# HGRN2 mixer: the third decay level's block scores move from the VectorE mask-and-add to ScalarE copies

A Trainium2 kernel in raw Bass, reviewed for correctness before it was run.

## The reference

~~~python
import jax, jax.numpy as jnp
from jax import lax
import numpy as np
D_MODEL = 1024
BATCH = 1
SEQ = 512
DEPTH = 1
MEM_LEN = 256
ATT_HEADS = 16
ATT_KV_HEADS = 4
ATT_HEAD_DIM = 64
WINDOW = 128
HG_HEADS = 8
HG_DK = 128
HG_DV = D_MODEL // HG_HEADS
HG_CHUNK = 64
X_HEADS = 4
X_HEAD_DIM = D_MODEL // X_HEADS
N_GROUPS = 4
EXPERTS_PER_GROUP = 8
N_EXPERTS = N_GROUPS * EXPERTS_PER_GROUP
TOP_K = 2
EXPERT_FF = 512
EPS = 1e-6
NEG_BIG = -1e30
F_FLOOR = 1e-30
ATT_Q = ATT_HEADS * ATT_HEAD_DIM
ATT_KV = ATT_KV_HEADS * ATT_HEAD_DIM
HG_K = HG_HEADS * HG_DK
HG_V = HG_HEADS * HG_DV
IN_WIDTHS = (ATT_Q, ATT_KV, ATT_KV, HG_K, HG_K, HG_V, HG_V, D_MODEL, D_MODEL)
P_IN = ATT_Q + 2 * ATT_KV + 2 * HG_K + 2 * HG_V + 2 * D_MODEL
kernel_name = "hybrid_swa_sink_hgrn2_gated_merge_hier_moe"
def rms_norm(x, g):
    xf = x.astype(jnp.float32)
    y = xf * lax.rsqrt(jnp.mean(xf * xf, axis=-1, keepdims=True) + EPS)
    return (y * g.astype(jnp.float32)).astype(x.dtype)
def sliding_window_attention(q, k, v, sinks):
    B, S = q.shape[0], q.shape[1]
    nb = S // WINDOW
    G = ATT_HEADS // ATT_KV_HEADS
    f32 = jnp.float32
    qb = q.reshape(B, nb, WINDOW, ATT_KV_HEADS, G, ATT_HEAD_DIM).astype(f32)
    kb = k.reshape(B, nb, WINDOW, ATT_KV_HEADS, ATT_HEAD_DIM).astype(f32)
    vb = v.reshape(B, nb, WINDOW, ATT_KV_HEADS, ATT_HEAD_DIM).astype(f32)
    def with_prev(t):
        prev = jnp.pad(t[:, :-1], ((0, 0), (1, 0), (0, 0), (0, 0), (0, 0)))
        return jnp.concatenate([prev, t], axis=2)
    kk, vv = with_prev(kb), with_prev(vb)
    s = jnp.einsum('bnqhgd,bnshd->bnhgqs', qb, kk) * (ATT_HEAD_DIM ** -0.5)
    qi = jnp.arange(WINDOW)[:, None]
    kj = jnp.arange(2 * WINDOW)[None, :]
    dist = qi + WINDOW - kj
    blk = jnp.arange(nb)[:, None, None]
    valid = (dist >= 0) & (dist < WINDOW) & ((blk > 0) | (kj >= WINDOW))
    s = jnp.where(valid[None, :, None, None], s, NEG_BIG)
    sink = sinks.astype(f32).reshape(ATT_KV_HEADS, G)[None, None, :, :, None, None]
    m = jnp.maximum(jnp.max(s, axis=-1, keepdims=True), sink)
    p = jnp.where(valid[None, :, None, None], jnp.exp(s - m), 0.0)
    denom = jnp.sum(p, axis=-1, keepdims=True) + jnp.exp(sink - m)
    o = jnp.einsum('bnhgqs,bnshd->bnqhgd', p / denom, vv)
    return o.reshape(B, S, ATT_Q)
def hgrn2_chunkwise(q, k, logf, v):
    B, S = q.shape[0], q.shape[1]
    nc = S // HG_CHUNK
    def to_chunks(t):
        return t.reshape(B, nc, HG_CHUNK, HG_HEADS, t.shape[-1]).transpose(1, 0, 3, 2, 4)
    causal = jnp.tril(jnp.ones((HG_CHUNK, HG_CHUNK), dtype=bool))
    def step(state, xs):
        qc, kc, gc, vc = xs
        b = jnp.cumsum(gc, axis=2)
        o_inter = jnp.einsum('bhtk,bhkv->bhtv', qc * jnp.exp(b), state)
        diff = b[:, :, :, None, :] - b[:, :, None, :, :]
        decay = jnp.where(causal[:, :, None], jnp.exp(jnp.minimum(diff, 0.0)), 0.0)
        a = jnp.einsum('bhtk,bhtsk,bhsk->bhts', qc, decay, kc)
        o_intra = jnp.einsum('bhts,bhsv->bhtv', a, vc)
        b_last = b[:, :, -1:, :]
        new_state = (jnp.exp(b_last[:, :, 0, :])[..., None] * state
                     + jnp.einsum('bhsk,bhsv->bhkv', kc * jnp.exp(jnp.minimum(b_last - b, 0.0)), vc))
        return new_state, o_inter + o_intra
    s0 = jnp.zeros((B, HG_HEADS, HG_DK, HG_DV), jnp.float32)
    _, o = lax.scan(step, s0, (to_chunks(q), to_chunks(k), to_chunks(logf), to_chunks(v)))
    return o.transpose(1, 0, 3, 2, 4).reshape(B, S, HG_HEADS, HG_DV)
def cross_attention(h, memn, w_q, w_kv, w_o):
    B, S = h.shape[0], h.shape[1]
    q = (h @ w_q).reshape(B, S, X_HEADS, X_HEAD_DIM)
    k, v = jnp.split(memn @ w_kv, 2, axis=-1)
    k = k.reshape(B, -1, X_HEADS, X_HEAD_DIM)
    v = v.reshape(B, -1, X_HEADS, X_HEAD_DIM)
    s = jnp.einsum('bqhd,bmhd->bhqm', q, k).astype(jnp.float32) * (X_HEAD_DIM ** -0.5)
    p = jax.nn.softmax(s, axis=-1)
    o = jnp.einsum('bhqm,bmhd->bqhd', p, v.astype(jnp.float32)).reshape(B, S, D_MODEL)
    return o.astype(h.dtype) @ w_o
def hierarchical_moe(h, w_router, b_router, w_gate_up, w_down):
    B, S, D = h.shape
    t = h.reshape(B * S, D)
    logits = (t @ w_router + b_router).astype(jnp.float32)
    g_prob = jax.nn.softmax(logits[:, :N_GROUPS], axis=-1)
    e_logits = logits[:, N_GROUPS:].reshape(-1, N_GROUPS, EXPERTS_PER_GROUP)
    g_top, g_idx = lax.top_k(g_prob, 1)
    e_in = jnp.take_along_axis(e_logits, g_idx[:, :, None], axis=1)[:, 0]
    e_top, e_idx = lax.top_k(e_in, TOP_K)
    e_w = jax.nn.softmax(e_top, axis=-1) * g_top
    eid = g_idx * EXPERTS_PER_GROUP + e_idx
    combine = jnp.sum(jax.nn.one_hot(eid, N_EXPERTS, dtype=jnp.float32) * e_w[..., None], axis=1)
    out = jnp.zeros((B * S, D), jnp.float32)
    for e in range(N_EXPERTS):
        gate, up = jnp.split(t @ w_gate_up[e], 2, axis=-1)
        y = (jax.nn.silu(gate) * up) @ w_down[e]
        out = out + combine[:, e:e + 1] * y.astype(jnp.float32)
    return out.astype(h.dtype).reshape(B, S, D)
def setup_inputs(seed: int = 0) -> dict:
    key = jax.random.key(seed)
    ks = jax.random.split(key, 20)
    n = jax.random.normal
    D = D_MODEL
    return {
        "x": n(ks[0], (BATCH, SEQ, D), jnp.float32),
        "mem": n(ks[1], (BATCH, MEM_LEN, D), jnp.float32),
        "mix_norm": 1.0 + 0.05 * n(ks[2], (DEPTH, D), jnp.float32),
        "w_in": n(ks[3], (DEPTH, D, P_IN), jnp.float32) * D ** -0.5,
        "b_in": 0.02 * n(ks[4], (DEPTH, P_IN), jnp.float32),
        "attn_sinks": 0.5 * n(ks[5], (DEPTH, ATT_HEADS), jnp.float32),
        "hg_lb_logits": 0.5 * n(ks[6], (DEPTH, HG_K), jnp.float32),
        "hg_out_norm": 1.0 + 0.05 * n(ks[7], (DEPTH, HG_DV), jnp.float32),
        "w_out": n(ks[8], (DEPTH, D, D), jnp.float32) * D ** -0.5,
        "cross_norm": 1.0 + 0.05 * n(ks[9], (DEPTH, D), jnp.float32),
        "mem_norm": 1.0 + 0.05 * n(ks[10], (D,), jnp.float32),
        "w_cq": n(ks[11], (DEPTH, D, D), jnp.float32) * D ** -0.5,
        "w_ckv": n(ks[12], (DEPTH, D, 2 * D), jnp.float32) * D ** -0.5,
        "w_co": n(ks[13], (DEPTH, D, D), jnp.float32) * D ** -0.5,
        "ffn_norm": 1.0 + 0.05 * n(ks[14], (DEPTH, D), jnp.float32),
        "w_router": n(ks[15], (DEPTH, D, N_GROUPS + N_EXPERTS), jnp.float32) * D ** -0.5,
        "b_router": 0.01 * n(ks[16], (DEPTH, N_GROUPS + N_EXPERTS), jnp.float32),
        "w_gate_up": n(ks[17], (DEPTH, N_EXPERTS, D, 2 * EXPERT_FF), jnp.float32) * D ** -0.5,
        "w_down": n(ks[18], (DEPTH, N_EXPERTS, EXPERT_FF, D), jnp.float32) * EXPERT_FF ** -0.5,
        "final_norm": 1.0 + 0.05 * n(ks[19], (D,), jnp.float32),
    }
def reference(x, mem, mix_norm, w_in, b_in, attn_sinks, hg_lb_logits, hg_out_norm, w_out,
              cross_norm, mem_norm, w_cq, w_ckv, w_co, ffn_norm, w_router, b_router,
              w_gate_up, w_down, final_norm):
    B, S = x.shape[0], x.shape[1]
    f32 = jnp.float32
    offs = [sum(IN_WIDTHS[:i + 1]) for i in range(len(IN_WIDTHS) - 1)]
    lb_soft = jax.nn.softmax(hg_lb_logits.astype(f32), axis=0)
    lb_all = jnp.cumsum(lb_soft, axis=0) - lb_soft[0]
    memn = rms_norm(mem, mem_norm)
    for l in range(DEPTH):
        h = rms_norm(x, mix_norm[l])
        proj = h @ w_in[l] + b_in[l]
        q_a, k_a, v_a, q_h, f_h, i_h, og_h, g_a, g_h = jnp.split(proj, offs, axis=-1)
        att = sliding_window_attention(
            q_a.reshape(B, S, ATT_HEADS, ATT_HEAD_DIM),
            k_a.reshape(B, S, ATT_KV_HEADS, ATT_HEAD_DIM),
            v_a.reshape(B, S, ATT_KV_HEADS, ATT_HEAD_DIM),
            attn_sinks[l])
        lb = lb_all[l].reshape(HG_HEADS, HG_DK)
        fpre = f_h.astype(f32).reshape(B, S, HG_HEADS, HG_DK)
        f_gate = lb + (1.0 - lb) * jax.nn.sigmoid(fpre)
        logf = jnp.log(jnp.maximum(f_gate, F_FLOOR))
        k_h = (1.0 - lb) * jax.nn.sigmoid(-fpre)
        qh = jax.nn.silu(q_h.astype(f32)).reshape(B, S, HG_HEADS, HG_DK)
        vh = i_h.astype(f32).reshape(B, S, HG_HEADS, HG_DV)
        o_h = hgrn2_chunkwise(qh, k_h, logf, vh)
        hg = rms_norm(o_h, hg_out_norm[l]).reshape(B, S, HG_V) * jax.nn.silu(og_h.astype(f32))
        mix = (jax.nn.sigmoid(g_a.astype(f32)) * att + jax.nn.sigmoid(g_h.astype(f32)) * hg).astype(x.dtype)
        x = x + mix @ w_out[l]
        x = x + cross_attention(rms_norm(x, cross_norm[l]), memn, w_cq[l], w_ckv[l], w_co[l])
        x = x + hierarchical_moe(rms_norm(x, ffn_norm[l]), w_router[l], b_router[l], w_gate_up[l], w_down[l])
    return rms_norm(x, final_norm)
_drawn_inputs = setup_inputs
def setup_inputs(seed=0):
    import zlib
    import numpy as np
    out = dict(_drawn_inputs(seed))
    spreads = {}
    factors = {'attn_sinks': 8.0,
     'cross_norm': 3.005,
     'mem_norm': 2.872,
     'ffn_norm': 2.717,
     'b_router': 6.891}
    for name, (base, spread) in spreads.items():
        noise = np.random.default_rng([zlib.crc32(name.encode()), seed]).standard_normal(out[name].shape)
        drawn = base * np.exp(spread * noise) if base else spread * noise
        out[name] = __import__('jax').numpy.asarray(drawn.astype(out[name].dtype))
    for name, factor in factors.items():
        out[name] = (out[name] * factor).astype(out[name].dtype)
    return out
~~~

## The kernel before

This version passed the check below.

Parts that the change does not touch are left out, as marked.

~~~python
import numpy as np
import concourse.bass as bass
from concourse import mybir
from concourse.alu_op_type import AluOpType as ALU
from contextlib import ExitStack
F32 = mybir.dt.float32
BF16 = mybir.dt.bfloat16
I32 = mybir.dt.int32
U32 = mybir.dt.uint32
ACT = mybir.ActivationFunctionType
AX = mybir.AxisListType
P = 128
SEQ, D, MEM = 512, 1024, 256
NT, MT, KC = SEQ // P, MEM // P, D // P
HEADS, KVH, HD = 16, 4, 64
NJ = 8
XH, XD = 4, 256
NG, EPG, NE, FF = 4, 8, 32, 512
EPS, NEG, FLOOR, BIG = 1e-6, -1e30, 1e-30, 1e38
LN_CUT = 2.0 ** -60
ATT_SCALE, X_SCALE = HD ** -0.5, XD ** -0.5
C_QA, C_KA, C_VA, C_QH, C_FH, C_IH, C_OG, C_GA, C_GH = 0, 1024, 1280, 1536, 2560, 3584, 4608, 5632, 6656
LN_EXP_SET = "natural_log_exp_and_others"
SLOTS = 64
NB = 7
WB = 3
LEVELS = 7
FAR_ROW = 2.0 ** 20
LATE = 2
EARLY, REST = 6, 512
SPLITS = NT * D // REST
PAIRS_OF = ((0, 1), (4, 6), (3, 5))
PAIR_AT = (0, 7, 15)
ITEMS = 22
VALUE_AT = 14
HALF_K, HALF_T = KC // 2, SEQ // 2
# ... lines 37 to 49 left out
class Order:
# ... lines 51 to 54 left out
    def wait(self):
        if self.last:
            self.eng.wait_ge(*self.last)
            self.last = None
def build_kernel(nc, x, mem, mix_norm, w_in, b_in, attn_sinks, hg_lb_logits, hg_out_norm, w_out, cross_norm,
                 mem_norm, w_cq, w_ckv, w_co, ffn_norm, w_router, b_router, w_gate_up, w_down, final_norm, out):
    with ExitStack() as whole:
        def sb(name, shape, dt=F32, ctx=whole):
            return ctx.enter_context(nc.sbuf_tensor(name, shape, dt))
        psum = [whole.enter_context(nc.psum_tensor(f"bank{i}", [P, 512], F32)) for i in range(8)]
# ... lines 65 to 89 left out
        weights_landed = {n: [whole.enter_context(nc.semaphore(f"{n}_landed{i}")) for i in range(WB)]
                          for n in ("gate_up_lo", "gate_up_hi", "down")}
        ring_landed = [whole.enter_context(nc.semaphore(f"ring_landed{q}")) for q in range(4)]
        mem_home, k_home = (nc.dram_tensor(n, (P, KC, MEM), F32, kind="Internal").ap() for n in ("mem_home", "k_home"))
        x_home = nc.dram_tensor("x_home", (P, NT, D), F32, kind="Internal").ap()
        x_away = whole.enter_context(nc.semaphore("x_away"))
        y_dram = nc.dram_tensor("expert_out", ((NE - LATE) * SLOTS, D), F32, kind="Internal").ap()
        x_kept = nc.dram_tensor("x_kept", (P, KC, SEQ), F32, kind="Internal").ap()
# ... lines 98 to 110 left out
        win_landed = [front_scope.enter_context(nc.semaphore(f"win_landed{i}")) for i in range(NB)]
# ... lines 112 to 130 left out
def setup_phase(nc, psum, v):
    g = v
    with ExitStack() as ctx:
        def sb(name, shape, dt=F32):
            return ctx.enter_context(nc.sbuf_tensor(name, shape, dt))
        def sem(name):
            return ctx.enter_context(nc.semaphore(name))
# ... lines 138 to 172 left out
        BLOCKS = KC + 4
        MEM_BANKS = (4, 5, 2, 3)
# ... lines 175 to 198 left out
        def _(act):
# ... lines 200 to 222 left out
            for k in range(KC):
                act.wait_ge(tr_x, k + 1)
                act.activation(x_t[:, k], psum[4 + k % 2][:], ACT.Copy).then_inc(x_got, 1)
        @block.gpsimd
        def _(pool):
# ... lines 228 to 322 left out
        def _(dve):
# ... lines 324 to 327 left out
            def root(tiles, cols, first):
                dve.wait_ge(rooted, 2 if first == 0 else 4)
                newton(dve, st, r[:, cols], a[:, cols], ss[:, cols], g["eps"][:, 0:1])
                for t in range(tiles):
                    last = dve.tensor_scalar(diag[:, t], ident[:], r[:, first + t:first + t + 1], None, ALU.mult)
                last.then_inc(spread, 1)
            for k in range(KC):
                dve.wait_ge(tr_mem, k + 1)
# ... lines 336 to 369 left out
            for q in range(2):
                n = KC + q
                dve.wait_ge(mm_done, n + 1)
                for u in range(2):
                    src = slice(u * HD, (u + 1) * HD)
                    for half in range(2):
                        last = dve.tensor_scalar(g["k_dup"][half * HD:(half + 1) * HD, 2 * q + u], psum[n % 4][src, :],
                                                 b[src, C_KA // P + q:C_KA // P + q + 1], None, ALU.add)
                last.then_inc(evac, 1)
            for q in range(2):
                n = KC + 2 + q
# ... lines 381 to 384 left out
def mixer_phase(nc, psum, g):
    ident, eps = g["ident"], g["eps"]
    with ExitStack() as ctx:
        def sb(name, shape, dt=F32, c=ctx):
            return c.enter_context(nc.sbuf_tensor(name, shape, dt))
        mix = g["mix"]
        with ExitStack() as inner:
            def t2(name, shape=(P, SEQ)):
                return [sb(f"{name}{i}", list(shape), c=inner) for i in range(2)]
            def sem(name):
                return inner.enter_context(nc.semaphore(name))
# ... lines 396 to 435 left out
            sinke, mst, diag, ost, om, osqd, rst, fin = (sem("sink_exp"), sem("mixer_steps"), sem("diag_mm"),
                                                         sem("hgrn_out"), sem("out_mean"), sem("out_squared"),
                                                         sem("out_rstd"), sem("mixed"))
            SA, SB_, AL0, AL1, MX0, MX1 = psum[2], psum[3], psum[4], psum[5], psum[6], psum[7]
            units = [(u, n) for n in range(NT) for u in range(2)]
            def score_at(u, n):
                bank = (SA, SB_) if n < 2 else (AL0, AL1)
                c = 0 if n == 0 else P if n == 1 else (n - 2) * 2 * P
                return bank[u], c, (P if n == 0 else 2 * P)
# ... lines 445 to 449 left out
            PROJ, MIX, BANKS_READ, Q_READ = 9, 22, 21, 15
# ... lines 451 to 453 left out
            parts = [flat[:, 6 * SEQ + n * HALF_T:6 * SEQ + (n + 1) * HALF_T] for n in range(3)]
            gh = tmp[:].rearrange("p l c t -> p (l c t)")
            quarter = token_quarters(h_mix)
            t_1, t_2, t_3, t_4 = (g["h_sums"][:, i] for i in range(4))
# ... lines 458 to 469 left out
            def _(sp):
                win = g["w_in"][0].rearrange("(k p) f -> p k f", p=P)
                FREED = {0: 7, 1: None, 4: 14, 6: None, 2: 15, 5: 22, 3: None}
# ... lines 473 to 504 left out
            def _(pool):
                def sums_of(t, par, pos):
                    a, b = (ring[q] for q in PAIRS_OF[pos])
                    n = 3 * t + pos
                    s_1, s_2, s_4 = w_sums[(par + pos) % 2]
                    low, high = slice(0, HALF_K), slice(HALF_K, KC)
                    if pos:
                        pool.wait_ge(items, ITEMS * t + ITEMS + (7 if pos == 2 else 0))
# ... lines 513 to 576 left out
            def _(pe):
# ... lines 578 to 582 left out
                def product(t, par, pos, i):
                    a, b = (ring[q] for q in PAIRS_OF[pos])
                    s_1, s_2, s_4 = w_sums[(par + pos) % 2]
                    high = slice(HALF_K, KC)
                    w, h, summed, fresh = ((a, quarter[0][0], 0, True), (a[:, high], quarter[1][0], 0, True),
                                           (s_2, t_2, 2, False), (b, t_3, 3, True), (s_1, t_1, 1, False),
# ... lines 589 to 599 left out
                def values(t):
                    pe.wait_ge(landed[2], 16 * t + 16)
                    bank = before(t, VALUE_AT)
                    for tt in range(NT):
                        cs = slice(tt * P, (tt + 1) * P)
                        for k in range(KC):
                            mm = pe.matmul(bank[:, cs], h_mix[:, k, cs], ring[2][:, k], start=(k == 0), stop=(k == KC - 1))
                    mm.then_inc(items, 1)
                def turn(t, par, m, kv, kvn):
                    mp = 1 - par
                    def head(q):
                        if m is not None:
                            piece(q, m, mp)
                    if t is None:
                        for q in range(NB):
                            memory_values(q)
                            head(q)
                        memory_values(NB)
                        return
                    for i in range(4):
                        product(t, par, 0, i)
                    head(0)
                    for i in range(4, 7):
                        product(t, par, 0, i)
                    for i in range(7):
                        product(t, par, 1, i)
                    head(3)
                    values(t)
                    head(4)
                    for i in range(4):
                        product(t, par, 2, i)
                    head(5)
                    for i in range(4, 7):
                        product(t, par, 2, i)
                    head(6)
                def memory_values(n):
                    q = n % NB
# ... lines 637 to 645 left out
                def level(l, m, mp):
                    pe.wait_ge(mul, 7 * m + l + 1)
                    if l in (4, 6):
                        pe.wait_ge(acc, 7 * m + l - 2)
                    h = 64 >> l
                    bank, c0 = (AL0, AL1)[l // 2 % 2], 256 * (l % 2)
                    for c in range(NT):
                        rv = rr[l % 4][:, c * P:(c + 1) * P].rearrange("p (b h) -> p b h", h=2 * h)[:, :, h:2 * h]
                        mm = pe.matmul(bank[:, c0 + c * 64:c0 + c * 64 + 64], rr[l % 4][:, c * P:(c + 1) * P], rv,
                                       start=True, stop=True)
                    mm.then_inc(lev, 1)
                def transposes(first, last):
                    for i in range(first, last):
                        u, n, half = tiles[i]
                        bank = (SA, SB_)[i // 4 % 2]
# ... lines 661 to 663 left out
                def piece(q, m, mp):
                    if q == 0:
# ... lines 666 to 670 left out
                        for u, n in units:
                            bank, c, w = score_at(u, n)
                            rows = slice(u * HD, (u + 1) * HD)
                            k0 = max(n - 1, 0) * P
                            mm = pe.matmul(bank[:, c:c + w], qa[mp][rows, n * P:(n + 1) * P], kcur[mp][rows, k0:k0 + w],
                                           start=True, stop=True)
                        mm.then_inc(qk, 1)
                        for c in range(NT):
                            cs = slice(c * P, (c + 1) * P)
                            mm = pe.matmul(MX0[:, cs], kh[mp][:, cs], qh[mp][:, cs], start=True, stop=True)
                        mm.then_inc(diag, 1)
# ... lines 682 to 710 left out
                    if q == 6:
                        pe.wait_ge(st_up, 3 * m + 3)
                        pe.wait_ge(acc, 7 * m + 7)
                        for c in range(NT):
                            cs = slice(c * P, (c + 1) * P)
                            mm = pe.matmul(MX0[:, cs], vh[mp][:, c], aa[:, c], start=True, stop=(c == 0))
                            if c:
                                mm = pe.matmul(MX0[:, cs], state[:, c - 1], qe[:, cs], start=False, stop=True)
# ... lines 719 to 732 left out
            def _(act):
                act.preload_act_table_set(LN_EXP_SET)
                def head_now(t, par, kv):
                    act.activation(now[par][:], g["pack"][:, t, :], ACT.Copy).then_inc(cur, 1)
                    act.activation(kcur[par][:], g["k_dup"][:, kv, :], ACT.Copy).then_inc(k_cur, 1)
                def later(t):
                    return not (isinstance(t, int) and t == 0)
                def read(t, par, pos, i):
                    first, second = both(par, pos)
                    at = ITEMS * t + PAIR_AT[pos] + i
                    n = 3 * t + pos
                    low, high = slice(0, HALF_T), slice(HALF_T, SEQ)
                    dst, of = ((parts[0], None), (first[:, low], 0), (parts[1], None), (second[:, high], 1), (parts[2], None),
                               (second[:, low], 1), (first[:, high], 0))[i]
# ... lines 747 to 761 left out
                    if c is None:
                        act.activation(dst, bank, ACT.Copy).then_inc(taken, 1)
                    else:
                        if (pos, i) == (0, 3):
                            act.wait_ge(cur, t + 1)
                        act.activation(dst, bank, ACT.Identity, bias=now[par][:, c:c + 1]).then_inc(taken, 1)
                def gate(t, par, pos, of, dst, c):
                    src = both(par, pos)[of]
                    act.wait_ge(joined, 3 * (3 * t + pos) + (1 if of == 0 else 3))
                    act.wait_ge(taken, ITEMS * t + PAIR_AT[pos] + 7)
                    if c is None:
                        act.activation(dst, src, ACT.Exp, scale=-1.0).then_inc(exps, 1)
                    else:
                        act.wait_ge(cur, t + 1)
                        act.activation(dst, src, ACT.Exp, bias=now[par][:, c:c + 1], scale=-1.0).then_inc(exps, 1)
                def turn(t, par, m, kv, kvn):
                    mp = 1 - par
                    def head(what, *a):
                        if m is not None:
                            what(m, mp, *a)
                    if t is None:
                        for q in range(NB):
                            memory_rows(q)
                            for what, *a in ((((decayed_rows,),), ((sink_exp,), (row_exps, 0, 8), (decay_of, 2, 3)),
                                              ((scaled, 0), (scaled, 1), (decay_of, 4, 5)), ((state_rows,), (decay_of, 6, 7), (probs_out, 0, 1), (levels_out,)), (),
                                              ((probs_out, 2, 3),), ((normed,),))[q]):
                                head(what, *a)
                        memory_rows(NB)
                        return
                    if not later(t):
                        head_now(0, 0, 0)
                    for i in range(4):
                        read(t, par, 0, i)
                    head(decayed_rows)
                    for i in range(4, 7):
                        read(t, par, 0, i)
                    gate(t, par, 0, 0, e0, 0)
                    head(sink_exp)
                    for i in range(4):
                        head(row_exps, 2 * i, 2 * i + 2)
                        if i == 3:
                            head(decay_of, 2)
                        read(t, par, 1, i)
                    head(decay_of, 3)
                    if later(t):
                        act.wait_ge(e_used, 4 * t - 2)
                    gate(t, par, 0, 1, e1, None)
                    read(t, par, 1, 4)
                    head(scaled, 0)
                    read(t, par, 1, 5)
                    head(scaled, 1)
                    read(t, par, 1, 6)
                    head(decay_of, 4)
                    act.wait_ge(gates, t + 1)
                    act.activation(f1[:], f1[:], ACT.Ln).then_inc(lns, 1)
                    act.activation(f2[:], f2[:], ACT.Ln).then_inc(lns, 1)
                    act.wait_ge(e_used, 4 * t + 1)
                    gate(t, par, 1, 0, e0, None)
                    gate(t, par, 1, 1, gh, 4)
                    head(decay_of, 5)
                    head(state_rows)
                    head(probs_out, 0, 1)
                    head(levels_out)
                    head(decay_of, 6, 7)
                    if later(t):
                        act.wait_ge(fin, t)
                    act.wait_ge(items, ITEMS * t + ITEMS + VALUE_AT + 1)
                    act.activation(vh[par][:].rearrange("p c f -> p (c f)"), psum[VALUE_AT % 2][:],
                                   ACT.Copy).then_inc(taken, 1)
                    head(probs_out, 2, 3)
                    act.activation(vcur[par][:], g["v_kv"][:, :, bass.ds(kv * HD, HD)], ACT.Copy).then_inc(v_cur, 1)
                    if not (isinstance(t, int) and t == NJ - 1):
                        head_now(t + 1, 1 - par, kvn)
                    for i in range(7):
                        read(t, par, 2, i)
                    gate(t, par, 2, 1, ga[par][:], 3)
                    head(normed)
                def memory_rows(n):
                    act.wait_ge(items, ITEMS * NJ + ITEMS + n + 1)
                    act.wait_ge(proj_done, NJ)
                    for t in range(MT):
                        rows = act.activation(g["v_mem"][:, t, n * P:(n + 1) * P], psum[n % 2][:, t * P:(t + 1) * P], ACT.Copy,
                                              scale=g["mem_r"][:, t:t + 1])
                    rows.then_inc(taken, 1)
                def decay(i, m, src):
                    act.wait_ge(dif, 8 * m + i + 1)
                    act.activation(src[:], src[:], ACT.Exp).then_inc(exd, 1)
                def decay_of(m, mp, *which):
                    for i in which:
                        decay(i, m, (d_last, dd[0], dd[1], dd[2], dd[3], dd[0], dd[1], dd[2])[i])
                def decayed_rows(m, mp):
                    act.wait_ge(qkb, 2 * m + 2)
                    act.activation(e_b[:], bb[mp][:], ACT.Exp).then_inc(exd, 1)
                    decay_of(m, mp, 0, 1)
                def sink_exp(m, mp):
                    act.wait_ge(mxs, m + 1)
                    act.activation(den[:], den[:], ACT.Exp).then_inc(sinke, 1)
                def row_exps(m, mp, first, last):
                    for u, n in units[first:last]:
                        w = slice(P if n == 0 else 0, 2 * P)
                        act.activation(sc[:, u, n, w], sc[:, u, n, w], ACT.Exp, bias=negm[:, u, n:n + 1],
                                       accum_out=rs[:, u, n:n + 1]).then_inc(pex, 1)
                def scaled(m, mp, u):
                    if u == 0:
                        act.wait_ge(den_set, m + 1)
                    for n in range(NT):
                        w = slice(P if n == 0 else 0, 2 * P)
                        act.activation(sc[:, u, n, w], sc[:, u, n, w], ACT.Copy, scale=den[:, u, n:n + 1]).then_inc(pn, 1)
                def state_rows(m, mp):
                    act.wait_ge(ke_tr, m + 1)
                    act.activation(ke_t[:].rearrange("p c k -> p (c k)"), MX1[:], ACT.Copy).then_inc(ke_ev, 1)
                def probs_out(m, mp, *which):
                    for at in which:
                        act.wait_ge(ptr, 4 * m + at + 1)
                        w = 4 if at < 3 else 2
                        act.activation(pt[:, 4 * at:4 * at + w].rearrange("p c t -> p (c t)"),
                                       (SA, SB_)[at % 2][:, 0:w * P], ACT.Copy).then_inc(pev, 1)
                def levels_out(m, mp):
                    act.wait_ge(lev, 7 * m + 2)
                    act.wait_ge(ke_r, 2 * m + 1)
                    first, second = (AL0[:, n * 256:(n + 1) * 256].rearrange("p (c t) -> p c t", t=64) for n in range(2))
                    act.activation(aa[0:64, :, 64:128], first[0:64], ACT.Copy).then_inc(acc, 1)
                    act.activation(aa[0:32, :, 32:64], second[0:32, :, 0:32], ACT.Copy)
                    act.activation(aa[64:96, :, 96:128], second[64:96, :, 32:64], ACT.Copy).then_inc(acc, 1)
                def normed(m, mp):
                    act.wait_ge(ost, m + 1)
                    act.activation(osq[:], MX0[:], ACT.Square).then_inc(osqd, 1)
                    act.wait_ge(om, m + 1)
                    act.activation(rln[:], SA[:], ACT.Ln, bias=eps[:, 0:1]).then_inc(osqd, 1)
                    act.wait_ge(osqd, 3 * m + 2)
                    act.activation(rms[:], rln[:], ACT.Exp, scale=-0.5).then_inc(osqd, 1)
                turns(act, turn)
            @block.vector
            def _(dve):
                dve.sem_inc(fin, 1)
                dve.sem_inc(mst, MIX)
                order = Order(dve)
                def turn(t, par, m, kv, kvn):
                    mp = 1 - par
                    k = Steps(dve, mst, m + 1, MIX) if m is not None else None
                    if t is None:
                        for q in range(NB):
                            if q == 6:
                                att_gate(m, mp)
                            piece(q, m, mp, k)
                        k.close()
# ... lines 908 to 928 left out
                    st.close()
                    order.last = None
                def forget(t, par, st):
                    order.wait()
# ... lines 933 to 966 left out
                    order.ended(proj_done, t + 1)
                def att_gate(m, mp):
                    order.wait()
                    dve.wait_ge(exps, 5 * m + 5)
                    k = Steps(dve, late, m, 2)
                    k.link(dve.tensor_scalar(ga[mp][:], ga[mp][:], BIG, 1.0, ALU.min, ALU.add))
                    k.link(dve.reciprocal(ga[mp][:], ga[mp][:]))
                def mulq(l, m, mp):
                    order.wait()
                    h = 64 >> l
                    dve.wait_ge(exd, 9 * m + l + 3)
                    if l >= 4:
                        dve.wait_ge(lev, 7 * m + l - 3)
                    dk, dq = halves(dd[l % 4], h)
                    rk, rq = halves(rr[l % 4], h)
                    kk, qq = halves(kh[mp], h)[0], halves(qh[mp], h)[1]
                    dve.tensor_tensor(rk, kk, dk, ALU.mult)
                    dve.tensor_tensor(rq, qq, dq, ALU.mult).then_inc(mul, 1)
                    order.ended(mul, 7 * m + l + 1)
                def add(l, m, mst_, n):
                    order.wait()
                    if l == 2:
                        dve.wait_ge(acc, 7 * m + 2)
                    dve.wait_ge(lev, 7 * m + l + n)
                    bank = (AL0, AL1)[l // 2 % 2]
                    mst_.link(dve.tensor_tensor(
                        tmp[:, 0:n], bank[:, 0:n * 256].rearrange("p (l c t) -> p l c t", l=n, t=64),
                        g["level_mask"][:, l:l + n].unsqueeze(2).broadcast_to([P, n, NT, 64]), ALU.mult))
                    for i in range(l, l + n):
                        h = 64 >> i
                        av = aa[:].rearrange("p c (b i) -> p c b i", i=2 * h)[:, :, :, h:2 * h]
                        if i > l:
                            dve.wait_ge(acc, 7 * m + i)
                        dve.tensor_tensor(av, av, tmp[:, i - l].rearrange("p c (b i) -> p c b i", i=h),
                                          ALU.add).then_inc(acc, 1)
                    order.ended(acc, 7 * m + l + n)
                def piece(q, m, mp, k):
                    order.wait()
                    if q == 0:
                        dve.wait_ge(qk, m + 1)
                        dve.wait_ge(diag, m + 1)
                        dve.tensor_tensor(aa[:], MX0[:].rearrange("p (c t) -> p c t", t=P),
                                          ident[:].unsqueeze(1).broadcast_to([P, NT, P]), ALU.mult).then_inc(ke_r, 1)
                        for i, (u, n) in enumerate(units):
                            bank, c, w = score_at(u, n)
                            o = 2 * P - w
                            k.did(dve.tensor_tensor_reduce(sc[:, u, n, o:], bank[:, c:c + w], g["swa_mask"][:, o:],
                                                           ATT_SCALE, NEG, ALU.add, ALU.max, mx[:, u, n:n + 1]))
# ... lines 1015 to 1032 left out
                        dve.reciprocal(den[:], den[:]).then_inc(den_set, 1)
                        order.ended(den_set, m + 1)
                        mulq(1, m, mp)
                        mulq(2, m, mp)
                    if q == 3:
                        mulq(3, m, mp)
                        mulq(4, m, mp)
                    if q == 4:
                        mulq(5, m, mp)
                        mulq(6, m, mp)
                        order.wait()
                        dve.wait_ge(st_mm, m + 1)
                        for c in range(3):
                            if c == 0:
                                last = dve.tensor_copy(state[:, 0], MX0[:, 0:P])
                            else:
                                last = dve.scalar_tensor_tensor(state[:, c], state[:, c - 1],
                                                                e_b[:, c * P + P - 1:c * P + P],
                                                                MX0[:, c * P:(c + 1) * P], ALU.mult, ALU.add)
                            last.then_inc(st_up, 1)
                            dve.wait_ge(st_up, 3 * m + c + 1)
                        add(2, m, k, 2)
                    if q == 5:
                        add(4, m, k, 2)
                        add(6, m, k, 1)
                    if q == 6:
                        dve.wait_ge(pvd, m + 1)
                        order.wait()
                        k.did(dve.tensor_tensor(tmp_att[:], MX1[:], ga[mp][:], ALU.mult))
                        dve.wait_ge(osqd, 3 * m + 3)
                        newton(dve, k, rms[:], rln[:], SA[:], eps[:, 0:1])
                        k.link(dve.scalar_tensor_tensor(oo[:], MX0[:], g["gn_hg"][:, 0:1], rms[:], ALU.mult, ALU.mult))
                        assert k.n == BANKS_READ, k.n
                        k.link(dve.tensor_tensor(oo[:], oo[:], gg[mp][:], ALU.mult))
                        dve.tensor_tensor(mix[:, m, :], oo[:], tmp_att[:], ALU.add).then_inc(fin, 1)
                turns(dve, turn)
def cross_phase(nc, psum, g):
    ident, eps, mix = g["ident"], g["eps"], g["mix"]
    R = g["routing"]
    NR = NG + NE
    with ExitStack() as ctx:
        def sb(name, shape, dt=F32):
            return ctx.enter_context(nc.sbuf_tensor(name, shape, dt))
        def sem(name):
            return ctx.enter_context(nc.semaphore(name))
# ... lines 1078 to 1097 left out
        w_r_landed, x_back, gf_landed, w_r_set = sem("w_r_landed"), sem("x_back"), sem("gf_landed"), sem("w_r_scaled")
        scores, maxed, exped, normed, turned, rows, outs, taken = (
            sem(n) for n in ("x_scores", "x_max", "x_exp", "x_probs", "x_turned", "x_rows_s", "x_out", "x_taken"))
        x_steps = sem("x_steps")
# ... lines 1102 to 1114 left out
        ROUTE_EXP = (3, 21)
        LOGITS = (psum[2], psum[3], psum[6], psum[7])
# ... lines 1117 to 1152 left out
        def _(pe):
# ... lines 1154 to 1178 left out
            def turn_probs(h):
                pe.wait_ge(normed, h + 1)
                for m in range(MT):
                    if h:
# ... lines 1183 to 1267 left out
        def _(act):
# ... lines 1269 to 1272 left out
            for k in range(KC):
                act.wait_ge(evac, k + 1)
                act.activation(hg[:, k], x_t[:, k], ACT.Copy, scale=g["g_cross"][:, k:k + 1]).then_inc(hg_set, 1)
                act.activation(sq[:, k], x_t[:, k], ACT.Square).then_inc(squared, 1)
            act.wait_ge(mean_mm, 1)
# ... lines 1278 to 1280 left out
            for h in range(XH):
# ... lines 1282 to 1288 left out
                def rows_of(h):
                    for m in range(MT):
                        act.wait_ge(turned, MT * h + m + 1)
                        if h >= 2:
                            act.wait_ge(outs, 2 * (h - 1))
                        act.activation(pt[h % 2][:, m], psum[4 + m][:], ACT.Copy).then_inc(rows, 1)
                rows_of(h)
            for n in range(KC):
                act.wait_ge(back, n + 1)
                here = x_rows[:, :, n * P:(n + 1) * P]
                act.activation(here, psum[4 + n % 2][:].rearrange("p (t f) -> p t f", f=P), ACT.Copy).then_inc(back_got, 1)
                act.wait_ge(back_got, n + 1)
                for t in range(NT if n < KC - 1 else 2):
# ... lines 1302 to 1311 left out
            for t in range(NT):
                act.activation(h_rows[:, t], h_rows[:, t], ACT.Copy, scale=r_s[:, t:t + 1]).then_inc(scaled, 1)
            act.wait_ge(rt, ROUTE_EXP[0])
            act.activation(gp[:], gp[:], ACT.Exp).then_inc(r_exp, 1)
# ... lines 1316 to 1318 left out
        def _(dve):
# ... lines 1320 to 1333 left out
            def probs(h):
                dve.wait_ge(exped, NT * (h + 1))
                st.link(dve.reciprocal(den[:, h], rs[:, h]))
                dve.tensor_tensor(sc[h % 2], sc[h % 2], den[:, h].unsqueeze(2).broadcast_to([P, NT, MEM]),
                                  ALU.mult).then_inc(normed, 1)
            def head_out(h):
                for c in range(2):
# ... lines 1341 to 1371 left out
            def rows_scaled(n):
                dve.wait_ge(back_got, n + 1)
                c = slice(n * P, (n + 1) * P)
                dve.tensor_tensor(h_rows[:, :, c], x_rows[:, :, c],
                                  gf_row[:, c].unsqueeze(1).broadcast_to([P, NT, P]), ALU.mult).then_inc(back_got_v, 1)
# ... lines 1377 to 1393 left out
            for t in range(NT):
                last = dve.scalar_tensor_tensor(lg[:, t], LOGITS[t][:, 0:NR], r_s[:, t:t + 1], g["router_b"][:],
                                                ALU.mult, ALU.add)
            k.link(last)
            gl = lg[:, :, 0:NG]
            def bc(t, n):
# ... lines 1400 to 1442 left out
CHUNKS = {"gate_up_lo": ("w_gate_up", 0, 0), "gate_up_hi": ("w_gate_up", 1, 1), "down": ("w_down", None, 2)}
# ... lines 1444 to 1458 left out
def expert_phase(nc, psum, g):
    ident, h_rows = g["ident"], g["h_rows"]
    R = g["routing"]
    y_dram = g["y_dram"]
    y_over = nc.dram_tensor("over_out", (NE * (SEQ - SLOTS), D), F32, kind="Internal").ap()
    FC = FF // P
    with ExitStack() as ctx:
        def sb(name, shape, dt=F32, c=ctx):
            return c.enter_context(nc.sbuf_tensor(name, shape, dt))
        def sem(name, c=ctx):
            return c.enter_context(nc.semaphore(name))
# ... lines 1470 to 1547 left out
        with ExitStack() as inner:
# ... lines 1549 to 1562 left out
            G, R_, U, Y, T = psum[0], psum[1], (psum[2], psum[3]), (psum[4], psum[5]), (psum[6], psum[7])
            PAIRS = NE // 2
# ... lines 1565 to 1567 left out
            FIRST, EACH, LOOPS = 8, 6, 3
# ... lines 1569 to 1650 left out
            def scalar_main(act):
                act.preload_act_table_set(LN_EXP_SET)
                def take(e, q):
                    act.wait_ge(turned, e + 1)
                    after(act, gu_mm, e - 1)
                    act.activation(xg[q][:].rearrange("p c h s -> p (c h s)"), G[:], ACT.Copy).then_inc(gath_got, 1)
                def gathered_rows(e):
                    act.wait_ge(gathered, e + 1)
                    after(act, turned, e)
                    act.activation(xr[:], R_[:], ACT.Copy).then_inc(xr_got, 1)
                def rows_out(e, q, i):
                    act.wait_ge(dn_mm, e + 1)
                    if isinstance(e, int) and e >= NE - LATE:
                        act.wait_ge(stored[1], 16 * (PAIRS - 1))
                        for n in range(2):
                            rows = slice((q ^ n) * SLOTS, (q ^ n) * SLOTS + SLOTS)
                            act.activation(late_yy[n][rows, :], Y[q][rows, :], ACT.Copy).then_inc(y_got if n else late_got, 1)
                        return
                    after(act, stored[q], 16 * i)
                    act.activation(yy[q][:], Y[q][:], ACT.Copy).then_inc(y_got, 1)
                def hidden_rows(e, q):
                    act.wait_ge(hid_turned, e + 1)
# ... lines 1673 to 1690 left out
                def late_rows_of(n):
                    act.wait_ge(maxrow_got, n + 2)
                    act.wait_ge(dn_mm, NE - 2)
                    act.activation(late_turned[n].rearrange("p t s -> p (t s)"), R_[:], ACT.Copy).then_inc(late_got, 1)
                gathered_rows(0)
                take(0, 0)
# ... lines 1697 to 1704 left out
            TABLE = 37
# ... lines 1706 to 1837 left out
def overflow_pass(nc, psum, g, v, ctx):
    R = g["routing"]
# ... lines 1840 to 1845 left out
    FC = FF // P
    PASSES = SEQ // SLOTS - 1
# ... lines 1848 to 1850 left out
    used = ctx.enter_context(nc.semaphore("over_steps"))
    LOADS = len(range(0, NE, WB))
    G, R_, U, Y, T = psum[0], psum[1], psum[2], psum[4], psum[6]
# ... lines 1854 to 1886 left out
    def scalar_over(act, longest):
        act.sem_inc(stored, 32)
        def turn(p, e, n):
            act.wait_ge(gathered, n + NE + 1)
            act.activation(xr[:], R_[:], ACT.Copy).then_inc(xr_got, 1)
            act.wait_ge(turned, n + NE + 1)
            act.activation(xg[:].rearrange("p c h s -> p (c h s)"), G[:], ACT.Copy).then_inc(got, 1)
            act.wait_ge(gu_mm, n + NE + 1)
            act.activation(ee[:], U[:, 0:FF // 2], ACT.Exp, scale=-1.0).then_inc(ex, 1)
            act.wait_ge(hid_turned, n + NE + 1)
            take_hidden(act, 0, T).then_inc(hid_got, 1)
            act.wait_ge(dn_mm, n + NE + 1)
            act.activation(yy[:], Y[:], ACT.Copy).then_inc(y_got, 1)
            row = bass.ds(act.snap(n * SLOTS), SLOTS)
            act.wait_ge(y_got, n + NE + 1)
# ... lines 1902 to 1922 left out
def finish_phase(nc, psum, g, v, ctx):
    x_rows, eps, R = g["h_rows"], g["eps"], g["routing"]
    y_dram, y_stored = v["y_dram"], v["stored"]
    def sb(name, shape, dt=F32):
        return ctx.enter_context(nc.sbuf_tensor(name, shape, dt))
    def sem(name):
        return ctx.enter_context(nc.semaphore(name))
# ... lines 1930 to 1937 left out
    EARLY_ROWS = NE - LATE
# ... lines 1939 to 1989 left out
    def vector_last(dve):
        k = Steps(dve, v["table_steps"], 1, v["TABLE"] + 1 + NT)
        dve.wait_ge(g_landed, 16)
        for t in range(NT):
# ... lines 1994 to 1996 left out
            for n, bank in enumerate(sum_banks(t)):
                half = slice(n * 512, (n + 1) * 512)
                last = dve.scalar_tensor_tensor(y2[:, t, half], bank[:], rf[:, c], final_g[:, half], ALU.mult, ALU.mult)
            last.then_inc(done, 1)
    def scalar_last(act):
        act.wait_ge(v["dn_mm"], EARLY_ROWS)
# ... lines 2003 to 2016 left out
_INS = ["x", "mem", "mix_norm", "w_in", "b_in", "attn_sinks", "hg_lb_logits", "hg_out_norm", "w_out", "cross_norm",
        "mem_norm", "w_cq", "w_ckv", "w_co", "ffn_norm", "w_router", "b_router", "w_gate_up", "w_down", "final_norm"]
def kernel(**inputs):
# ... lines 2020 to 2023 left out
    for name in _INS:
        a = np.ascontiguousarray(inputs[name])
        arrays[f"in_{name}"] = a
        args.append(nc.dram_tensor(f"in_{name}", a.shape, mybir.dt.from_np(a.dtype), kind="ExternalInput").ap())
    out = nc.dram_tensor("out", (1, SEQ, D), F32, kind="ExternalOutput").ap()
# ... lines 2029 to 2032 left out
~~~

## The change

The intra-chunk matrix `aa` is built from seven decay levels, and ScalarE already copies the blocks of levels 0 and 1 straight out of PSUM. The change gives level 2 the same treatment. Its four blocks have key rows starting at partitions 0, 32, 64 and 96, so four small ScalarE copies can replace a masked multiply and an add over the whole tile on VectorE. VectorE keeps level 3 by itself and levels 4 to 6 as before, and `acc` still counts seven steps per head.

~~~diff
--- before.py
+++ after.py
@@ -783,9 +783,9 @@
                         for q in range(NB):
                             memory_rows(q)
                             for what, *a in ((((decayed_rows,),), ((sink_exp,), (row_exps, 0, 8), (decay_of, 2, 3)),
                                               ((scaled, 0), (scaled, 1), (decay_of, 4, 5)), ((state_rows,), (decay_of, 6, 7), (probs_out, 0, 1), (levels_out,)), (),
-                                              ((probs_out, 2, 3),), ((normed,),))[q]):
+                                              ((probs_out, 2, 3), (third_level_out,)), ((normed,),))[q]):
                                 head(what, *a)
                         memory_rows(NB)
                         return
                     if not later(t):
@@ -828,8 +828,9 @@
                     act.wait_ge(items, ITEMS * t + ITEMS + VALUE_AT + 1)
                     act.activation(vh[par][:].rearrange("p c f -> p (c f)"), psum[VALUE_AT % 2][:],
                                    ACT.Copy).then_inc(taken, 1)
                     head(probs_out, 2, 3)
+                    head(third_level_out)
                     act.activation(vcur[par][:], g["v_kv"][:, :, bass.ds(kv * HD, HD)], ACT.Copy).then_inc(v_cur, 1)
                     if not (isinstance(t, int) and t == NJ - 1):
                         head_now(t + 1, 1 - par, kvn)
                     for i in range(7):
@@ -882,8 +883,15 @@
                     first, second = (AL0[:, n * 256:(n + 1) * 256].rearrange("p (c t) -> p c t", t=64) for n in range(2))
                     act.activation(aa[0:64, :, 64:128], first[0:64], ACT.Copy).then_inc(acc, 1)
                     act.activation(aa[0:32, :, 32:64], second[0:32, :, 0:32], ACT.Copy)
                     act.activation(aa[64:96, :, 96:128], second[64:96, :, 32:64], ACT.Copy).then_inc(acc, 1)
+                def third_level_out(m, mp):
+                    act.wait_ge(lev, 7 * m + 3)
+                    third = AL1[:, 0:256].rearrange("p (c t) -> p c t", t=64)
+                    for b in range(4):
+                        keys = slice(32 * b, 32 * b + 16)
+                        last = act.activation(aa[keys, :, 32 * b + 16:32 * b + 32], third[keys, :, 16 * b:16 * b + 16], ACT.Copy)
+                    last.then_inc(acc, 1)
                 def normed(m, mp):
                     act.wait_ge(ost, m + 1)
                     act.activation(osq[:], MX0[:], ACT.Square).then_inc(osqd, 1)
                     act.wait_ge(om, m + 1)
@@ -984,14 +992,14 @@
                     dve.tensor_tensor(rq, qq, dq, ALU.mult).then_inc(mul, 1)
                     order.ended(mul, 7 * m + l + 1)
                 def add(l, m, mst_, n):
                     order.wait()
-                    if l == 2:
-                        dve.wait_ge(acc, 7 * m + 2)
+                    if l == 3:
+                        dve.wait_ge(acc, 7 * m + 3)
                     dve.wait_ge(lev, 7 * m + l + n)
                     bank = (AL0, AL1)[l // 2 % 2]
                     mst_.link(dve.tensor_tensor(
-                        tmp[:, 0:n], bank[:, 0:n * 256].rearrange("p (l c t) -> p l c t", l=n, t=64),
+                        tmp[:, 0:n], bank[:, l % 2 * 256:(l % 2 + n) * 256].rearrange("p (l c t) -> p l c t", l=n, t=64),
                         g["level_mask"][:, l:l + n].unsqueeze(2).broadcast_to([P, n, NT, 64]), ALU.mult))
                     for i in range(l, l + n):
                         h = 64 >> i
                         av = aa[:].rearrange("p c (b i) -> p c b i", i=2 * h)[:, :, :, h:2 * h]
@@ -1050,9 +1058,9 @@
                                                                 e_b[:, c * P + P - 1:c * P + P],
                                                                 MX0[:, c * P:(c + 1) * P], ALU.mult, ALU.add)
                             last.then_inc(st_up, 1)
                             dve.wait_ge(st_up, 3 * m + c + 1)
-                        add(2, m, k, 2)
+                        add(3, m, k, 1)
                     if q == 5:
                         add(4, m, k, 2)
                         add(6, m, k, 1)
                     if q == 6:
~~~

## The check

The check is the build for the chip, then a run in the instruction-level simulator with its race detector on. The run must end, and the outputs must be finite and agree with the reference within bounds. The ways it can end:

A. it passes
B. a data race: two accesses to the same memory (SBUF, PSUM or DRAM) that nothing orders, a PSUM bank conflict among them
C. a semaphore race: a wait that different increments can meet, or an increment or clear that is not ordered with a wait and can change what the wait sees
D. deadlock or hang: instructions wait on each other for ever, whether the build finds the cycle, the simulator stops, or the run times out
E. NaN or inf turns up in an output or on the way
F. wrong values: finite, but they differ from the reference by more than the check allows
G. a read of memory that was never written or still holds another tile's data, or an access out of bounds
H. the build refuses the kernel: no space, an operand or instruction that the hardware rules do not allow, or a check of the builder such as low-precision accumulation
I. the chip stops the program with an error

## The review, before the run

**Indices of the new copies.** Level 2 has h = 16, and `level` packs query columns as (block, h), so block b lies at columns 16b..16b+15 of each 64. The copy reads `third[keys, :, 16 * b:16 * b + 16]` and writes `aa[keys, :, 32 * b + 16:32 * b + 32]`, with keys 32b..32b+15. That is the first half of a block against its second half, which is correct.

The four targets do not overlap those of `levels_out` (rows 0-63 × cols 64-127, rows 0-31 × cols 32-63, rows 64-95 × cols 96-127). Plain overwriting is sound because `aa` is zero off the diagonal after the multiply by `ident`. ScalarE has already waited for that write through `ke_r, 2 * m + 1`. Start partitions are 0, 32, 64 and 96 on both sides.

**Level 3 alone on VectorE.** `add(3, m, k, 1)` picks AL1 (3//2 % 2 = 1) and columns 256:512, where `level(3)` writes (`c0 = 256`). For `add(4, .., 2)` the new slice is 0:512, and for `add(6, .., 1)` it is 0:256, both as before. `tmp[:, 0:1]` and `level_mask[:, 3:4]` agree in shape. There is still one `link`, so `assert k.n == BANKS_READ` holds.

**acc counts.** Per head ScalarE adds 2 and then 1, and VectorE adds 4, which totals 7. VectorE waits for `acc` 7m+3 before it touches `aa`, so its fourth increment cannot come early. The `order.ended` value is 7m+4, which `add(4)` needs. PE `level(4)` waits 7m+2, and `level(6)` waits 7m+4, so both readers of AL1 are finished by then. The next head's `levels_out` sits behind `ke_r` of that head, which VectorE issues after its piece 5.

**Deadlock.** `add(3)` now also depends on ScalarE's read of `values(t)` and on `probs_out` 2 and 3. In a normal turn ScalarE takes `probs_out(2, 3)` before `read(t, par, 2, 0)`. PE item 17 needs item 15 taken, so transposes 8..13 must be issued no later than PE piece 4. The new copy has the same limit: `level(2)` must not sit in PE piece 5. In the final memory turn `level(6)` must not sit in piece 4, because `memory_rows(5)` comes before the copy. The VectorE order (`mulq(5)`, `mulq(6)` in piece 4, adds 4 to 6 in piece 5) makes both safe placements likely, but the PE lines are not shown.

**AL1 while level 3 is being written: least trust.** Levels 2 and 3 share bank AL1, at columns 0:256 and 256:512. Before the change, the level scores in AL1 were read only after `lev` reached 7m+4, when both matmul groups had finished. `levels_out` likewise waits `lev, 7 * m + 2`, both levels of AL0, before reading either half.

The new code waits only `act.wait_ge(lev, 7 * m + 3)`. With m = 0, `lev` = 3 is the end of level 2, and the next `lev` step on PE is level 3, writing AL1[:, 256:512]. `level(3)` itself waits only for `mul`, not for `acc`, so nothing there holds it back while ScalarE reads AL1[:, 0:256]. The Trainium skill's PSUM page says a TensorE write and a ScalarE read of one bank and quadrant collide even at disjoint columns.

The only other cover is indirect. If `level(3)` precedes transposes 8..13 or `values(t)` in PE order, the waits on `ptr` or `items` imply it is done. Placing the copy after `probs_out(2, 3)`, although VectorE's add now waits on it, suggests PE runs those transposes first and levels 2 and 3 afterwards. In that order the bank conflict is open in every normal turn. A wait of 7m+4 would close it in any order.

**Numerics.** The products are the same without the mask multiply. No NaN source is added.

Chances: A 0.39, B 0.43, C 0.02, D 0.10, E 0.01, F 0.02, G 0.01, H 0.01, I 0.01.

Forecast: B

## The result

The version failed with a data race.

~~~text
PsumBankConflict: PSUM bank conflict (core 0): Activation READ(bank5) and the earlier PE WRITE(bank5) both use PSUM bank 5, partitions 0-31, and nothing orders them: the earlier instruction is PE instruction #452 and engine Activation is only synchronized with PE instructions through #448. Two engines may not access one 2048-byte PSUM bank within the same 32-partition quadrant at the same time, reads included and whether or not their bytes overlap (here partitions 0-127 on PE and 0-15 on Activation): the bank is one single-ported RAM per partition and the hardware does not arbitrate. On trn2 the NEFF runs to completion and NRT reports TRAINIUM_NC_ERROR_TYPE_PSUM_COLLISION (NRT_EXEC_COMPLETED_WITH_ERR, code 1004), a colliding read can return corrupted data and a colliding Activation or DVE write is mostly dropped; measured for every pairing of a PE write, an Activation read or write and a DVE read or write in one block, clean across quadrants and across banks. Order the two with a semaphore wait, or put them on different banks. (neuron-cc's scheduler fences such pairs, in a pass concourse does not run; Tile serializes the accesses to each PSUM bank.)
Prior Instruction I-1558 :  PE Matmult out=[dt.float32@bank5_set+448:[[512, 128], [1, 64]]] in=[dt.float32@rr3_set+392:[[512, 128], [16, 8], [1, 8]], dt.float32@rr3_set+384:[[512, 128], [1, 128]]] start_tensor_calc=True stop_tensor_calc=True tile_size=(128, 128) tile_position=(0, 0)  update:S[level_mm]++1
Current Instruction I-2918 : ACT Activation wait:S[level_mm]>=R[Activation_tmp_2915] out=[dt.float32@aa_set+16:[[512, 16], [128, 4], [1, 16]]] in=[dt.float32@bank5_set:[[512, 16], [64, 4], [1, 16]], 0, 1, 0] func=ActivationFunctionType.Copy 
~~~

## The repair

A later version passed the same check. Against the failing version:

~~~diff
--- before.py
+++ after.py
@@ -879,19 +879,19 @@
                                        (SA, SB_)[at % 2][:, 0:w * P], ACT.Copy).then_inc(pev, 1)
                 def levels_out(m, mp):
                     act.wait_ge(lev, 7 * m + 2)
                     act.wait_ge(ke_r, 2 * m + 1)
                     first, second = (AL0[:, n * 256:(n + 1) * 256].rearrange("p (c t) -> p c t", t=64) for n in range(2))
                     act.activation(aa[0:64, :, 64:128], first[0:64], ACT.Copy).then_inc(acc, 1)
                     act.activation(aa[0:32, :, 32:64], second[0:32, :, 0:32], ACT.Copy)
                     act.activation(aa[64:96, :, 96:128], second[64:96, :, 32:64], ACT.Copy).then_inc(acc, 1)
                 def third_level_out(m, mp):
-                    act.wait_ge(lev, 7 * m + 3)
+                    act.wait_ge(lev, 7 * m + 4)
                     third = AL1[:, 0:256].rearrange("p (c t) -> p c t", t=64)
                     for b in range(4):
                         keys = slice(32 * b, 32 * b + 16)
                         last = act.activation(aa[keys, :, 32 * b + 16:32 * b + 32], third[keys, :, 16 * b:16 * b + 16], ACT.Copy)
                     last.then_inc(acc, 1)
                 def normed(m, mp):
                     act.wait_ge(ost, m + 1)
                     act.activation(osq[:], MX0[:], ACT.Square).then_inc(osqd, 1)
                     act.wait_ge(om, m + 1)
~~~

## Why

Level 2 and level 3 of the HGRN2 matrix share PSUM bank 5. In `level`, `bank, c0 = (AL0, AL1)[l // 2 % 2], 256 * (l % 2)` gives AL1 at columns 0:256 for l = 2 and AL1 at columns 256:512 for l = 3. AL1 is `psum[5]`. Each call issues four matmuls, and the last one does `mm.then_inc(lev, 1)`, so `lev` reaches 7m+3 at the end of level 2 and 7m+4 at the end of level 3.

The new ScalarE reader waits with `act.wait_ge(lev, 7 * m + 3)`. That covers the data it reads, but not the next writer of the same bank. `level(3)` begins with `pe.wait_ge(mul, 7 * m + l + 1)`. Its extra wait on `acc` is only for `if l in (4, 6)`, so nothing in `level(3)` holds it back until ScalarE has finished. TensorE may therefore write AL1[:, 256:512] while ScalarE copies out of AL1[:, 0:256].

The message names exactly this pair:

- The prior matmul writes `bank5_set+448`. 448 = 256 + 3 × 64, so it is level 3 with c = 3, the last of the four.
- Its operand `rr3_set+392` is 384 + 8: chunk 3, shifted by h = 64 >> 3 = 8. It carries `update:S[level_mm]++1`.
- The current instruction reads `bank5_set` on 16 partitions and writes `aa_set+16`. That is the b = 0 copy of `third_level_out`.
- ScalarE is ordered with PE only through #448, and the matmul is #452. The gap of four fits the four matmuls of level 3 issued directly after level 2, with #448 the last one that the wait for 7m+3 covers.

For the reported copy this also settles the question that the left-out PE lines left open: no wait that ScalarE had passed by then, on `ptr` or `items` included, implies that level 3 is finished.

The earlier version did not have the fault. There the level scores in AL1 were read first by `add(2, m, k, 2)`, whose `dve.wait_ge(lev, 7 * m + l + n)` is 7m+4, after both levels of the bank. The change took level 2 out of that pair and kept only the wait its own data needs. The neighbouring `levels_out` reads AL0 in halves, but waits for both levels with `lev, 7 * m + 2`.

The repair is one line: the wait becomes `act.wait_ge(lev, 7 * m + 4)`. The increment to 7m+4 sits on level 3's last matmul, so ScalarE reads only after PE has finished levels 2 and 3, which fill both halves of the bank.

The other side was already held. The next level written to AL1 is level 6, which waits for `acc` at 7m+4. That value needs the increment of `third_level_out` (7m+3) and the one of `add(3, m, k, 1)`. VectorE's read of AL1 in `add(3, ...)` comes after `acc` 7m+3, hence after the ScalarE copies. The repair is a real ordering and not a way to quiet the check; the repaired version passed.

The block indices in `third_level_out`, the new slice in `add`, the `l == 3` test and the placement of the copy were not touched, and are no part of this fault.

The printed wait does not say in which trip the conflict was found, since the waited value is in a register. The evidence does not show whether the two accesses overlapped in simulated time: the message says that nothing orders them.

## On a chip

It can do harm on a chip: the Trainium skill's PSUM page says that a TensorE write and a ScalarE read of one bank and quadrant, even at disjoint columns, raise a collision error (status 1004) and that colliding reads return wrong data, which here would go into `aa`. Whether the two meet depends on timing, since the code lets `level(3)` run during the copies but does not force it. Not run on a chip.

## The review in hindsight

The forecast was right, and so was the place it trusted least. The deciding step was to ask who writes the bank next, not only who produced the data: "with m = 0, `lev` = 3 is the end of level 2, and the next `lev` step on PE is level 3, writing AL1[:, 256:512]". It then checked that "`level(3)` itself waits only for `mul`, not for `acc`", so the reverse direction was open as well.

Two comparisons supported it: the old reader waited for 7m+4, and `levels_out` waits for both levels of AL0. The review also named the value that the repair uses.

Its margin over a pass was narrow, and the one cover it named, an indirect order through `ptr` or `items`, depended on PE lines that are left out. From the placement of the copy it inferred that PE issues levels 2 and 3 late. The message bears out the part that matters: ScalarE was synchronised only through the instruction four before the last matmul of level 3.

## What to carry to other kernels

When a reader of a shared PSUM bank is split off and given to another engine, count its wait against every writer of that bank, not only against the producer of the columns it reads. The Trainium skill's PSUM page makes bank and quadrant the unit, so disjoint columns are no protection. Where several matmul groups fill one bank, check that the first read waits for the last group, or that the later group's writer waits for the earlier reader; check the next refill of the bank and its readers on other engines as well. When one combined consumer is cut in two, compare each new wait with the old combined one.
